# A change to a kernel

A Trainium2 kernel in raw Bass. Each change is traced through the code before it is run; then its result is given, and at the end why.

## The inputs

From the reference program:

~~~python
D_MODEL = 1024
BATCH = 1
SEQ = 512
DEPTH = 2
HEAD_DIM = 64
HGRN_WIDTH = D_MODEL // 4
HGRN_HEADS = HGRN_WIDTH // HEAD_DIM
HGRN_CHUNK = 64
FOURIER_WIDTH = D_MODEL // 4
FOURIER_GROUPS = FOURIER_WIDTH // HEAD_DIM
ATTN_WIDTH = D_MODEL // 2
ATTN_HEADS = ATTN_WIDTH // HEAD_DIM
MIX_WIDTH = HGRN_WIDTH + FOURIER_WIDTH + ATTN_WIDTH
DILATED_PATTERNS = ((128, 1), (512, 4), (2048, 16))
ROPE_THETA = 10000.0
D_FF = 4 * D_MODEL
RMS_EPS = 1e-6
NEG_BIG = -1e30
IN_SPLITS = (HGRN_WIDTH, HGRN_WIDTH, HGRN_WIDTH, HGRN_WIDTH, HGRN_WIDTH, FOURIER_WIDTH, ATTN_WIDTH, ATTN_WIDTH, ATTN_WIDTH)
IN_WIDTH = sum(IN_SPLITS)
SPLIT_POINTS = [sum(IN_SPLITS[:i + 1]) for i in range(len(IN_SPLITS) - 1)]
DEPTH_2 = 1
RW_HEADS = 8
RW_HEAD_DIM = 64
RW_DIM = RW_HEADS * RW_HEAD_DIM
W_LORA = 64
A_LORA = 64
G_LORA = 128
GN_EPS = 64e-5
MLA_HEADS = 8
QK_NOPE = 64
QK_ROPE = 32
V_HEAD = 64
Q_LORA = 384
KV_LORA = 256
Q_BLOCK = 128
N_GROUPS = 4
EXPERTS_PER_GROUP = 8
TOP_K = 2
def setup_inputs(seed=0):
    out = dict(first_inputs(seed))
    for name, value in second_inputs(seed + 1).items():
        if name != "x":
            out[name + "_2"] = value
    return out
def setup_inputs(seed=0):
    import zlib
    import numpy as np
    out = dict(_drawn_inputs(seed))
    spreads = {}
    factors = {'rw_w_up_2': 18.456,
     'rw_a0_2': 2.843,
     'rw_gn_w_2': 21.872,
     'rw_gn_b_2': 25.311,
     'mla_g_qa_2': 8.0,
     'mla_g_kva_2': 5.657,
     'moe_b_group_2': 19.603,
     'moe_b_router_2': 28.003,
     'final_norm_g_2': 7.765,
     'rw_k_k_2': 3.56,
     'rw_k_a_2': 4.042,
     'ffn_norm_g_2': 6.005}
    for name, (base, spread) in spreads.items():
        noise = np.random.default_rng([zlib.crc32(name.encode()), seed]).standard_normal(out[name].shape)
        drawn = base * np.exp(spread * noise) if base else spread * noise
        out[name] = __import__('jax').numpy.asarray(drawn.astype(out[name].dtype))
    for name, factor in factors.items():
        out[name] = (out[name] * factor).astype(out[name].dtype)
    return out
~~~

## The kernel

This version passes the check below. Parts that the changes do not touch are left out, as marked.

~~~python
from contextlib import ExitStack
import numpy as np
import concourse.bass as bass
from concourse import mybir
F32 = mybir.dt.float32
F32R = mybir.dt.float32r
I32 = mybir.dt.int32
U8 = mybir.dt.uint8
U32 = mybir.dt.uint32
ALU = mybir.AluOpType
ACT = mybir.ActivationFunctionType
AX_X = mybir.AxisListType.X
ADD, SUB, MUL, MAX, MIN = ALU.add, ALU.subtract, ALU.mult, ALU.max, ALU.min
S = 512
D = 1024
SLOT = 2048
# ... lines 17 to 30 stand in the diff
VO = {}
_n = 0
# ... lines 33 to 38 left out
class Book:
    def __init__(self, nc, ctx):
        self.nc, self.ctx = nc, ctx
        self.handles, self.values, self.count = {}, {}, {}
        self.counting = True
    def begin(self):
        self.counting, self.count = False, {}
# ... lines 46 to 49 left out
    def at(self, name, *key):
        return (self.handle(name), 0) if self.counting else (self.handles[name], self.values[name, key])
    def did(self, name, *key, by=1):
        n = self.count[name] = self.count.get(name, 0) + by
        if self.counting:
            assert (name, key) not in self.values, (name, key)
            self.values[name, key] = n
        assert self.values[name, key] == n, (name, key)
        return self.handle(name), by
    def sent(self, name, *key):
        return self.did(name, *key, by=16)
    def last(self, name):
        return self.handle(name), self.count.get(name, 0)
    def mark(self, name, *key):
        self.values[name, key] = self.count[name]
# ... lines 65 to 74 left out
class Eng:
    def __init__(self, raw):
        self.raw, self.seen = raw, {}
    def wait_ge(self, sem, value):
        if value > self.seen.get(sem.name, 0):
            self.seen[sem.name] = value
            self.raw.wait_ge(sem, value)
    def mm(self, o, l, r, start=True, stop=True):
        return self.raw.matmul(o, l, r, start=start, stop=stop)
    def tr(self, o, i, ident):
        return self.raw.matmul(o, i, ident, is_transpose=True, start=True, stop=True)
    def act(self, o, i, f, scale=1.0, bias=None, accum=None):
        if bias is None and accum is None:
            return self.raw.activation(o, i, f, scale=scale)
        if accum is None:
            return self.raw.activation(o, i, f, scale=scale, bias=bias)
        return self.raw.activation(o, i, f, scale=scale, bias=bias, accum_out=accum)
    def tt(self, o, a, b, op):
        return self.raw.tensor_tensor(o, a, b, op)
    def ts(self, o, a, s1, s2, op0, op1=None):
        if op1 is None:
            return self.raw.tensor_scalar(o, a, s1, None, op0)
        return self.raw.tensor_scalar(o, a, s1, s2, op0, op1)
    def stt(self, o, a, s, b, op0, op1):
        return self.raw.scalar_tensor_tensor(o, a, s, b, op0, op1)
    def cp(self, o, a):
        return self.raw.tensor_copy(o, a)
    def recip(self, o, a):
        return self.raw.reciprocal(o, a)
# ... lines 104 to 107 left out
    def red(self, o, a, op):
        return self.raw.tensor_reduce(o, a, AX_X, op)
# ... lines 110 to 113 left out
    def dma(self, o, i):
        return self.raw.dma_start(o, i)
# ... lines 116 to 121 left out
class Arena:
    def __init__(self, A, lo, hi):
        self.A, self.lo, self.hi = A, lo, hi
    def take(self, n):
        assert self.lo + n <= self.hi, (self.lo, n, self.hi)
        self.lo += n
        return self.A[:, self.lo - n:self.lo]
    def last(self, n):
        self.hi -= n
        assert self.lo <= self.hi
        return self.A[:, self.hi:self.hi + n]
def bcast(ap, axis, n):
    a = ap.unsqueeze(axis)
    shape = list(a.shape)
    shape[axis] = n
    return a.broadcast_to(shape)
def t3(ap, n):
    return ap.rearrange("p (a b) -> p a b", a=n)
# ... lines 140 to 143 left out
        for _ in streams[c]:
            pass
class Lin:
    def __init__(self, n, chunks, kind, to=None, j=0, ly=0):
        self.n, self.chunks, self.kind, self.to, self.j, self.ly = n, chunks, kind, to, j, ly
def build(nc, I, out):
    ctx = ExitStack()
    with ctx:
        P = Book(nc, ctx)
        at, did, sent, last, mark = P.at, P.did, P.sent, P.last, P.mark
        def sb(stack, name, n, dt=F32):
            return stack.enter_context(nc.sbuf_tensor(name, [128, n], dt))
        C, V, M8 = sb(ctx, "C", NC32), sb(ctx, "V", NV), sb(ctx, "M8", 14 * 128, U8)
        X, TAB = sb(ctx, "X", 8 * S), sb(ctx, "TAB", 2 * S)
        raw = sb(ctx, "raw", NRAW * SLOT)
        small, RSb = sb(ctx, "small", 384), sb(ctx, "RS", S)
        RS = RSb[:, :]
# ... lines 161 to 164 left out
        HH, HL = sb(fast, "HH", 8 * S, F32R), sb(fast, "HL", 8 * S, F32R)
# ... lines 166 to 175 left out
        for i in range(2):
            with ExitStack() as st:
                R_ffn.append(sb(st, f"R_ffn{i}", 32 * S, F32R))
                with ExitStack() as inner:
                    S_op.append(sb(inner, f"S_op{i}", 6 * S))
                R_op.append(sb(st, f"R_op{i}", 16 * S, F32R))
# ... lines 182 to 188 stand in the diff
        def v(name, i=0, n=1):
            o, w = VO[name]
            return V[:, o + i:o + i + n]
        def bk(i):
            return psum[:, i, :]
        ident = c("ident")
        Xt, HHt, HLt = t3(X[:, :], 8), t3(HH[:, :], 8), t3(HL[:, :], 8)
        eps, gneps = small[:, 0:1], small[:, 2:3]
        rcol = small[:, 232:236]
# ... lines 198 to 204 left out
        def chunk(src, kind="split"):
# ... lines 206 to 210 left out
        def lin(src, kind, to=None, j=0, ly=0):
            lins.append(Lin(len(lins), [chunk(x) for x in src], kind, to, j, ly))
            return lins[-1]
        def slot(n):
            return raw[:, n % NRAW * SLOT:(n % NRAW + 1) * SLOT]
# ... lines 216 to 218 left out
        class Mix:
            pass
# ... lines 221 to 271 left out
                f.half.append((up, down))
            return m
# ... lines 274 to 279 stand in the diff
        s2.yrw = t3(ar.take(4 * S), 4)
        s2.tmp = ar.last(2 * S)
        s2.keep = [s2.tmp[:, 0:S], s2.tmp[:, S:2 * S]]
        rw_at = ar.lo
        s2.sgd = ar.take(S)
        s2.Z = t3(ar.take(12 * S), 12)
        s2.zr, s2.zk, s2.zv = s2.Z[:, 0:4], s2.Z[:, 4:8], s2.Z[:, 8:12]
        s2.aa, s2.kkv = t3(ar.take(4 * S), 4), t3(ar.take(4 * S), 4)
        keep_at = ar.lo
        s2.cb = [ar.take(S + 1) for _ in range(2)]
        s2.df = [ar.take(S) for _ in range(2)]
        s2.zwa = ar.take(S)
        s2.wa, s2.gu = ar.last(S), ar.last(S)
        Bw, E1, E2 = ar.take(4 * 516), ar.take(4 * 516), ar.take(4 * 516)
        s2.Bw, s2.E1, s2.E2 = Bw, E1, E2
        s2.B3, s2.E13, s2.E23 = (x.rearrange("p (g j) -> p g j", j=129) for x in (Bw, E1, E2))
        s2.midc, s2.e_in, s2.e_out, s2.e_all = (small[:, 160 + 16 * i:176 + 16 * i] for i in range(4))
        ar.lo = keep_at
        s2.tok = [ar.take(S) for _ in range(3)]
        s2.G = [{n: ar.take(S) for n in ("AT", "X", "XT", "T1", "ak", "rb", "rk")} for _ in range(2)]
        s2.rhs, s2.sa = ar.take(S), ar.take(S)
        St, S0 = ar.take(256), ar.take(256)
        s2.St, s2.St3, s2.S03, s2.tmp256 = St, t3(St, 4), t3(S0, 4), s2.rhs[:, 0:256]
        s2.tab = [Bw[:, i * S:(i + 1) * S] for i in range(4)]
        ar.lo = keep_at
        s2.gn = [[ar.take(S) for _ in range(4)] for _ in range(2)]
        ar = Arena(A_sec, rw_at, NA)
        s2.ymla = t3(ar.take(4 * S), 4)
        mrg_at = ar.lo
        s2.qd, s2.kvd, s2.kr = t3(ar.take(3 * S), 3), t3(ar.take(2 * S), 2), ar.take(S)
        s2.lat = [s2.qd[:, i, :] for i in range(3)] + [s2.kvd[:, 0, :], s2.kvd[:, 1, :], s2.kr]
        s2.scratch, s2.rs1 = ar.take(2 * S), ar.take(S)
        s2.gb = ar.last(16 * S).rearrange("p (a b) -> p a b", a=16)
        s2.qn, s2.qr = t3(ar.take(4 * S), 4), t3(ar.take(2 * S), 2)
        s2.kn, s2.vt = t3(ar.take(4 * S), 4), t3(ar.take(4 * S), 4)
        s2.rt = ar.take(S)
        s2.Sb = [s2.scratch[:, 0:S], s2.scratch[:, S:2 * S], s2.rs1, s2.rt]
        s2.PT = [s2.qd[:, i, :] for i in range(3)] + [s2.kvd[:, 0, :]]
        s2.ms, s2.rs, s2.ris = (ar.take(32) for _ in range(3))
        ar = Arena(A_sec, mrg_at, NA)
        s2.tb, s2.tb2 = [ar.take(S) for _ in range(4)], [ar.take(S) for _ in range(2)]
        s2.sq2 = ar.take(2 * S)
        W2 = I["w_in2"]
        s2.shift = [lin([W2[j, 0]], "shift", j=j) for j in range(7)]
        s2.gates = [lin([W2[7 + j, 0]], "keep", ACT.Copy, j) for j in range(3)]
        s2.gates += [lin([W2[10 + j, 0]], "keep", ACT.Sigmoid, 3 + j) for j in range(8)]
        s2.qn_c, s2.qr_c, s2.kv_c = chunk(I["qn_up"], "raw"), chunk(I["qr_up"], "raw"), chunk(I["kv_up"], "raw")
        s2.wb_c = [[chunk(I["wb"][b, j], "raw") for b in range(2)] for j in range(2)]
        s2.out = [lin([I["w_out2"][j, 0]], "res", (s2.sq2, 5), j) for j in range(4)]
        s2.wr_c = chunk(I["wr"], "raw")
# ... lines 330 to 351 left out
        def dve_lo(e, u):
            if u < len(units):
                n, h = units[u]
                e.wait_ge(*at("w_hi", u))
                hi, lo = unit(u)
# ... lines 357 to 431 left out
        def act_made(e, l):
            for m in range(2):
# ... lines 434 to 454 left out
                elif l.kind == "hid":
                    f, half = l.to
                    t = 2 * l.j + m
                    e.wait_ge(*at("ffn_dve", l.ly, half, "sq", t))
                    e.act(f.hh[:, t, :], f.rl[m], ACT.Copy).then_inc(*did("ffn_act", l.ly, half, "hi", t))
                elif l.kind == "res" and l.to[1] is not None:
                    act_next(e, l, m)
        def act_next(e, l, m):
            sq, n = l.to
# ... lines 464 to 471 stand in the diff
            e.act(o, Xt[:, i, :], ACT.Square).then_inc(*did("nrm_act", n, "sq", i))
            if n == 3:
                if i >= 3:
                    e.wait_ge(*at("nrm_pool", "mix", "add", i - 2))
                o = s2.sum if i == 0 else s2.sq[m]
                e.act(o, Xt[:, i, :], ACT.Square, v("fn1", i)).then_inc(*did("nrm_act", "mix", "sq", i))
        def following(n, i):
            if n in (0, 2):
# ... lines 480 to 486 stand in the diff
            for m in range(2):
                ps = bank_of(l, m)
                if l.kind in ("rows", "copy"):
                    continue
                e.wait_ge(*at("lin_mm", l.n, m))
# ... lines 492 to 518 left out
            for m in range(2):
# ... lines 520 to 534 left out
                elif l.kind == "shift":
                    i, cb = 2 * l.j + m, s2.cb[m]
                    dst = s2.Z[:, i, :] if i < 12 else (s2.zwa if i == 12 else s2.sgd)
# ... lines 538 to 543 left out
            if l.kind == "hid":
                f, half = l.to
                for m in range(2):
                    t = 2 * l.j + m
                    e.wait_ge(*at("ffn_act", l.ly, half, "hi", t))
                    e.tt(f.hl[:, t, :], f.rl[m], f.hh[:, t, :].bitcast(F32), SUB).then_inc(
# ... lines 550 to 556 stand in the diff
            if l.kind == "res" and l.to[1] is not None:
                sq, n = l.to
                for m in range(2):
                    i = 2 * l.j + m
                    if 0 < i < 6:
                        e.wait_ge(*at("nrm_act", n, "sq", i))
                        if i > 1:
                            e.wait_ge(*at("nrm_pool", n, "add", i - 1))
# ... lines 565 to 591 left out
        def pe_sum8(e, n, tmp):
            for i in range(8):
                e.wait_ge(*at("nrm_act", n, "sq", i))
                e.mm(bk(7), c("ones"), tmp[:, i % 2 * S:(i % 2 + 1) * S], i == 0, i == 7).then_inc(
                    *did("nrm_pe", n, "sum", i))
        def act_square8(e, n, tmp):
            for i in range(8):
                if i >= 2:
                    e.wait_ge(*at("nrm_pe", n, "sum", i - 2))
                e.act(tmp[:, i % 2 * S:(i % 2 + 1) * S], Xt[:, i, :], ACT.Square).then_inc(*did("nrm_act", n, "sq", i))
            e.wait_ge(*at("nrm_pe", n, "sum", 7))
            e.act(RS, bk(7), ACT.Sqrt, 1.0 / D, eps).then_inc(*did("nrm_act", n, "root"))
        def pe_sum(e, n, sq):
            e.wait_ge(*at("nrm_pool", n, "add", 5))
            e.mm(bk(7), c("ones"), RS, True, False)
            e.wait_ge(*at("nrm_act", n, "sq", 6))
            e.mm(bk(7), c("ones"), sq[:, 0:S], False, False)
            e.wait_ge(*at("nrm_act", n, "sq", 7))
            e.mm(bk(7), c("ones"), sq[:, S:2 * S], False, True).then_inc(*did("nrm_pe", n, "sum"))
        def act_root(e, n):
            act_to(e, RS, n)
        def dve_inverse(e, n):
            e.wait_ge(*at("nrm_act", n, "root"))
            e.recip(RS, RS).then_inc(*did("nrm_dve", n, "rs"))
# ... lines 616 to 656 left out
            def next(self):
                self.n += 1
                return self.n - 1, bk(self.banks[(self.n - 1) % len(self.banks)])
# ... lines 660 to 667 left out
        def read(sem, turn, n):
            READER[turn.name, n] = sem
            return did(sem, turn.name, n)
        def halves(ap, l, second, lo=0):
# ... lines 672 to 764 left out
        def rec_act(e, x):
# ... lines 766 to 771 left out
            for dr in range(2):
# ... lines 773 to 779 left out
                fl = (x.B3[:, dr * 8:dr * 8 + 8, 1:129], x.B3[:, dr * 8:dr * 8 + 8, 0:128])
# ... lines 781 to 854 left out
        def rec_dve(e, x):
# ... lines 856 to 865 left out
            for dr in range(2):
# ... lines 867 to 910 left out
                fl = (Bd[:, :, 1:129], Bd[:, :, 0:128])
# ... lines 912 to 1081 left out
        def col(x, p, hh):
# ... lines 1083 to 1219 left out
        def rw_pe(e):
            turn = Turn(RW, "rw")
            def bank():
                e.wait_ge(*freed(turn))
                return turn.next()[1]
# ... lines 1225 to 1568 left out
        def ml_pe(e):
            turn = Turn(ML, "ml")
            def bank():
                e.wait_ge(*freed(turn))
                return turn.next()[1]
# ... lines 1574 to 1704 left out
        def mrg_dve(e):
            e.wait_ge(*at("kg"))
            for i in range(4):
                j, b = divmod(i, 2)
                for m in range(4):
# ... lines 1710 to 1718 left out
                    e.tt(s2.tb2[m % 2], o, s2.gb[:, 8 + 4 * j + m, :], MUL).then_inc(*did("mrg_dve", i, m))
                    e.wait_ge(*last("mrg_dve"))
                    e.tt(s2.tb[m], s2.tb[m], s2.tb2[m % 2], ADD).then_inc(*did("mrg_dve", "add", 4 * j + m))
                    e.wait_ge(*at("mrg_act", "hi", 4 * j + m))
                    e.tt(HLt[:, 4 * j + m, :], s2.tb[m], HHt[:, 4 * j + m, :].bitcast(F32), SUB).then_inc(
                        *did("mrg_dve", "lo", 4 * j + m))
        def mrg_act(e):
# ... lines 1726 to 1761 stand in the diff
        XW.append(("dn", 31, 0))
        XN = {key: n for n, key in enumerate(XW)}
# ... lines 1764 to 1766 left out
        def sp_expert(e, n):
            kind, x, j = XW[n]
            if n >= NEXP:
                k0, x0, j0 = XW[n - NEXP]
                e.wait_ge(*at("mo_pe", k0, x0))
            src = I["w_gu"][x, j] if kind == "up" else I["w_dn"][x]
            e.dma(RX[:, n % NEXP * SLOT:(n % NEXP + 1) * SLOT], src).then_inc(*sent(f"x{n % NEXP}", *XW[n]))
        MO = tuple(range(8))
        def mo_pe(e):
            turn = Turn(MO, "mo")
# ... lines 1777 to 1791 stand in the diff
                    for f in range(4):
                        t = e.tr(b[:, f * 128:(f + 1) * 128], mo.H[:, f2 * 4 + f, k * 128:(k + 1) * 128], ident)
                    t.then_inc(*did("mo_pe", "row", k, f2))
            b = bank()
# ... lines 1796 to 1812 stand in the diff
                    b = bank()
                    for f in range(4):
                        t = e.tr(b[:, f * 128:(f + 1) * 128], mo.Xg[x % NB][:, (f2 * 4 + f) * 128:(f2 * 4 + f + 1) * 128], ident)
                    t.then_inc(*did("mo_pe", "xt", x, f2))
# ... lines 1817 to 1829 left out
            for x in range(32):
# ... lines 1831 to 1838 left out
                t.then_inc(*did("mo_pe", "up", x))
                if x < 31:
# ... lines 1841 to 1846 stand in the diff
                    t = e.tr(b[:, k * 128:(k + 1) * 128], mo.hu[x % 2][:, k * 128:(k + 1) * 128], ident)
# ... lines 1848 to 1877 stand in the diff
                n, b = turn.next()
                turn.next()
                e.wait_ge(*at("mo_pe", "xt", x, 0))
                if x >= 2:
                    e.wait_ge(*at("mo_pe", "up", x - 2))
                e.act(mo.XT[x % 2][:, 0:4, :], t3(b, 4), ACT.Copy).then_inc(*read("mo_act", turn, n))
# ... lines 1884 to 1895 left out
            for x in range(32):
                n, b = turn.next()
                e.wait_ge(*at("mo_pe", "up", x))
                if x >= 2:
                    e.wait_ge(*at("mo_dve", "hu", x - 2))
                e.act(mo.sg[x % 2], b[:, 0:256], ACT.Sigmoid).then_inc(*did("mo_act", "sg", x))
                if x < 31:
# ... lines 1903 to 1908 stand in the diff
                    e.wait_ge(*at("mo_pe", "dn", x - 2))
                e.act(mo.hT[x % 2], b[:, 0:256], ACT.Copy).then_inc(*read("mo_act", turn, n))
# ... lines 1911 to 1916 stand in the diff
                    e.wait_ge(*at("hd"))
                    e.wait_ge(*at("mo_dve", "idx"))
                if x >= NB:
                    e.wait_ge(*at("mo_pe", "xt", x - NB, 1))
                e.gather(mo.Xg[x % NB], hdram, mo.idx[:, x:x + 1]).then_inc(*sent(f"g{x % NB}", x))
            def scatter(x):
                e.wait_ge(*at("mo_act", "y", x))
# ... lines 1924 to 1934 left out
        def mo_dve(e):
            turn = Turn(MO, "mo")
            def step(ins, *key):
                ins.then_inc(*did("mo_dve", *key))
                e.wait_ge(*last("mo_dve"))
            def b4(x, n):
                return bcast(x, 2, n)
            def one_hot(key, dst, src, top, tmp, n):
                step(e.red(top, src, MAX), key, 0)
                step(e.tt(tmp, src, b4(top, n), ALU.is_equal), key, 1)
# ... lines 1945 to 2003 stand in the diff
                step(e.tt(mo.ne, mo.ne, mo.tw, ADD), "ne", lim)
            step(e.scan(mo.uc, c("ones")[:, 0:32], mo.ne), "uc")
            e.tt(mo.ux, mo.uc, mo.ne, SUB)
# ... lines 2007 to 2024 left out
            for x in range(32):
                n, b = turn.next()
                e.wait_ge(*at("mo_act", "sg", x))
                if x >= 2:
                    e.wait_ge(*at("mo_pe", "ht", x - 2))
                step(e.tt(mo.hu[x % 2], b[:, 0:256], mo.sg[x % 2], MUL), "hu0", x)
                e.tt(mo.hu[x % 2], mo.hu[x % 2], b[:, 256:512], MUL).then_inc(*read("mo_dve", turn, n))
                mark("mo_dve", "hu", x)
                if x < 31:
# ... lines 2034 to 2051 stand in the diff
        def inner(e):
            x = Eng(e.raw)
            x.seen = dict(e.seen)
            return x
        def ov_dve(e0):
# ... lines 2057 to 2059 left out
            with e0.raw.If(many > 0):
                e = inner(e0)
                def step(ins, *key):
                    ins.then_inc(*did("ov_dve", *key))
                    e.wait_ge(*last("ov_dve"))
                for j in range(7):
# ... lines 2066 to 2080 left out
                    for i, (o, src) in enumerate(((ov.pos, mo.pm), (ov.g, mo.G), (ov.r, mo.dst))):
                        step(e.tt(ov.tj, src, bcast(ov.sel, 1, 4), MUL), j, 12, i)
                        step(e.red(o, ov.tj, ADD), j, 13, i)
                    step(e.ts(ov.pos, ov.pos, ov.offs, None, ADD), j, 14)
# ... lines 2085 to 2091 stand in the diff
                    e.cp(mo.gsl[:, 0:1], bk(0)[:, 2:3]).then_inc(*did("ov_dve", j, "ix"))
                    e.wait_ge(*at("ov_pe", j, "xt"))
# ... lines 2094 to 2106 left out
        def ov_pe(e0):
            many = over(e0)
            with e0.raw.If(many > 0):
                e = inner(e0)
# ... lines 2111 to 2117 stand in the diff
                    for f in range(8):
                        t = e.tr(bk(f // 4)[:, f % 4 * 128:f % 4 * 128 + 128], mo.Xg[0][:, f * 128:(f + 1) * 128], ident)
# ... lines 2120 to 2162 left out
        def sp_program(e):
# ... lines 2164 to 2167 left out
            for n in range(2, len(chunks)):
                if n == s2.kv_c:
                    sp_second(e)
                if n == s2.shift[4].chunks[0]:
                    e.wait_ge(*at("nrm_act", 3, "root"))
                    e.dma(s2.wa, I["wa_up"]).then_inc(*sent("wa"))
                    e.dma(s2.gu, I["g_up"]).then_inc(*sent("gu"))
# ... lines 2175 to 2182 stand in the diff
                e.wait_ge(*at("mo_act", "row", k))
                e.dma(hdram[k * 128:(k + 1) * 128, :], mo.htok[:, k, :]).then_inc(*sent("hd", k))
# ... lines 2185 to 2187 left out
            for x in (31, 30, 29):
                e.wait_ge(*at(f"y{x % NB}", x))
# ... lines 2190 to 2199 stand in the diff
                e.dma(kept[2 * l.j + m], s2.keep[m]).then_inc(*sent(f"kept{m}", l.j))
        def sp_second(e):
# ... lines 2202 to 2214 left out
        def act_program(e):
# ... lines 2216 to 2224 left out
            sq = mixes[0].scratch
# ... lines 2226 to 2238 left out
            def positions():
                e.wait_ge(*at("nrm_dve", 3, "x", 7))
                e.dma(s2.tab[0].bitcast(I32), I["pos2"].partition_broadcast(128)).then_inc(*sent("pos", 32))
# ... lines 2242 to 2244 left out
            weave(RWKV, c=rw_act(e), g=act_lins(e, s2.gates))
            run(ml_act(e))
# ... lines 2247 to 2257 stand in the diff
            e.tt(lm, lbv[:, 0, :], lbv[:, 1, :], MAX).then_inc(*did("set_dve", "lm"))
            e.wait_ge(*last("set_dve"))
            e.tt(le0, lbv[:, 0, :], lm, SUB)
            e.tt(le1, lbv[:, 1, :], lm, SUB).then_inc(*did("set_dve", "le"))
# ... lines 2262 to 2294 left out
            weave(RWKV, c=rw_dve(e), g=dve_lins(e, s2.gates))
            run(ml_dve(e))
# ... lines 2297 to 2308 stand in the diff
            for i in range(1, 6):
                e.wait_ge(*at("nrm_act", -1, "sq", i))
                if i > 1:
                    e.wait_ge(*at("nrm_pool", -1, "add", i - 1))
                e.tt(RS, RS, mixes[0].scratch[:, i % 2 * S:(i % 2 + 1) * S], ADD).then_inc(*did("nrm_pool", -1, "add", i))
# ... lines 2314 to 2323 left out
        def pe_program(e):
# ... lines 2325 to 2333 left out
            run(ml_pe(e))
# ... lines 2335 to 2343 stand in the diff
        block = ctx.enter_context(nc.Block())
# ... lines 2345 to 2360 left out
def constants():
    f = np.float32
    C = np.zeros((128, NC32), f)
    def put(name, x):
        o, w = CO[name]
        C[:, o:o + w] = x
# ... lines 2367 to 2370 left out
    for name, w in (("rot64", 64), ("rot32", 32)):
        R = np.zeros((128, 128))
# ... lines 2373 to 2385 left out
    count = (delta <= 64) * 1.0 + ((delta <= 256) & (delta % 4 == 0)) + (delta % 16 == 0)
# ... lines 2387 to 2391 left out
    put("invf64", np.tile(iv, 4)[:, None])
    iv = (f(10000.0) ** (-np.arange(0, 32, 2, dtype=f) / f(32))).astype(f)
    put("invf32", np.tile(iv, 8)[:, None])
    put("iota", 32.0 - np.arange(32)[None])
# ... lines 2396 to 2401 stand in the diff
        m = same & ((i[:, None] >> l) % 2 == 0) & ((i[None] >> l) % 2 == 1)
# ... lines 2403 to 2415 left out
def layout(inp):
# ... lines 2417 to 2449 left out
    for k, x in vec.items():
# ... lines 2451 to 2456 stand in the diff
    from concourse.bass_utils import run_bass_kernel_spmd as _run
    nc = _bacc.Bacc("TRN2", target_bir_lowering=False, num_devices=1)
# ... lines 2459 to 2465 stand in the diff
~~~

## The check

Each version is built for the chip and then run in the instruction-level simulator with its race detector on. The run must end, and the outputs must be finite and agree with the reference within bounds. A version can fail by a data race, a semaphore race, a deadlock, NaN or inf, wrong values, a read of memory that it has not written, or a refusal by the build. The simulator fills memory that was never written with NaN and refuses most reads of bytes that still belong to an earlier tile.

## Change 1, to the kernel above

~~~diff
--- before.py
+++ after.py
@@ -17,14 +17,15 @@
 UNIT = 1024
 NRAW = 2
 NUNIT = 3
-NEXP = 7
+NEXP = 9
+NMOE = 21300
 BIG = 1.0e30
 MAGIC = 12582912.0
 CO = {}
 _n = 0
 for _name, _w in (("ident", 128), ("ones", 128), ("ones64", 128), ("rot64", 128), ("rot32", 128),
                   ("cd", 128), ("sd", 128), ("tmask", 896), ("causal", 512), ("strict", 128),
-                  ("incl", 128), ("invf64", 1), ("invf32", 1), ("iota", 32), ("io128", 128), ("tok", 4), ("tok2", 4)):
+                  ("incl", 128), ("invf64", 1), ("invf32", 1), ("iota", 32), ("io128", 128), ("tok", 4), ("tok2", 4), ("tok3", 4)):
     CO[_name] = (_n, _w)
     _n += _w
 NC32 = _n
@@ -182,7 +183,7 @@
         A_sec = phase("second", NA)[0]
         fast.close()
         with ExitStack() as st:
-            A_moe, RX = sb(st, "A_moe", 24000), sb(st, "ring_moe", NEXP * SLOT)
+            A_moe, RX = sb(st, "A_moe", NMOE), sb(st, "ring_moe", NEXP * SLOT)
         def c(name):
             o, w = CO[name]
             return C[:, o:o + w]
@@ -274,6 +275,7 @@
         mixes = [mix_memory(ly) for ly in range(2)]
         mixes[0].before, mixes[1].before = mixes[0].scratch, mixes[0].ffn.scratch
         s2 = Mix()
+        mo = Mix()
         s2.sum, s2.r1 = (S_op[1][:, i * S:(i + 1) * S] for i in (2, 5))
         s2.sq = [S_op[1][:, i * S:(i + 1) * S] for i in (3, 4)]
         ar = Arena(A_sec, 0, NA)
@@ -464,8 +466,7 @@
             i = 2 * l.j + m
             e.wait_ge(*at("lin_dve", "ps", l.n, m))
             hi, _, w = following(n, i)
-            if hi is not None:
-                e.act(hi, Xt[:, i, :], ACT.Copy, w).then_inc(*did("nrm_act", n, "hi", i))
+            e.act(hi, Xt[:, i, :], ACT.Copy, w).then_inc(*did("nrm_act", n, "hi", i))
             if i in (3, 4, 5, 6, 7):
                 e.wait_ge(*at("nrm_pool", n, "add", i - 2))
             o = RS if i == 0 else sq[:, m * S:(m + 1) * S]
@@ -480,7 +481,7 @@
                 f = mixes[n // 2].ffn
                 return f.oh[:, i, :], f.ol[:, i, :], v(f"mn{n // 2}", i)
             if n == 5:
-                return None, None, None
+                return mo.H[:, i, :], None, v("ffg", i)
             return HHt[:, i, :], HLt[:, i, :], both[:, i:i + 1] if n == 3 else v(f"an{(n + 1) // 2}", i)
         def dve_made(e, l):
             norm = 2 * l.ly if l.kind == "hid" else 3 if l.kind in ("shift", "keep") else 2 * l.ly - 1
@@ -550,7 +551,7 @@
                         *did("ffn_dve", l.ly, half, "lo", t))
         def dve_next(e, n, i):
             hi, lo, w = following(n, i)
-            if hi is not None:
+            if lo is not None:
                 e.wait_ge(*at("nrm_act", n, "hi", i))
                 e.stt(lo, Xt[:, i, :], w, hi.bitcast(F32), MUL, SUB).then_inc(*did("nrm_dve", n, "lo", i))
         def pool_made(e, l):
@@ -1726,36 +1727,41 @@
             for i in range(8):
                 e.wait_ge(*at("mrg_dve", "add", i))
                 e.act(HHt[:, i, :], s2.tb[i % 4], ACT.Copy).then_inc(*did("mrg_act", "hi", i))
-        mo = Mix()
-        ar = Arena(A_moe, 0, 24000)
-        mo.H = t3(ar.take(8 * S), 8)
-        mo.lg, mo.bb = t3(ar.take(144), 4), ar.take(36)
-        mo.gl, mo.fl, mo.pen = t3(ar.take(16), 4), t3(ar.take(128), 4), t3(ar.take(16), 4)
-        mo.cand, mo.oh1, mo.oh2, mo.G = (t3(ar.take(128), 4) for _ in range(4))
-        mo.cg = t3(ar.take(16), 4)
-        mo.mx, mo.gm, mo.gs, mo.m1, mo.m2, mo.ee, mo.g1, mo.g2 = (ar.take(4) for _ in range(8))
+        NB = 3
+        ar = Arena(A_moe, 0, 14336)
         mo.htok = t3(ar.take(4 * D), 4)
-        mo.Mk, mo.pm, mo.dst = (t3(ar.take(128), 4) for _ in range(3))
-        mo.tab = ar.take(4 * 96).rearrange("p (k e r) -> p k e r", k=4, r=3)
-        mo.cnt, mo.ne, mo.uc, mo.ux, mo.tw = (ar.take(32) for _ in range(5))
-        mo.flag = small[:, 250:251].bitcast(U32)
-        mo.Pm = [ar.take(S) for _ in range(2)]
-        mo.idx, mo.dix, mo.gsl = ar.take(32).bitcast(U32), ar.take(32).bitcast(U32), ar.take(32)
-        NB = 3
         mo.Xg = [ar.take(D) for _ in range(NB)]
         mo.XT = [t3(ar.take(D), 8) for _ in range(2)]
         mo.sg, mo.hu, mo.hT = ([ar.take(256) for _ in range(2)] for _ in range(3))
         mo.Y = [ar.take(D) for _ in range(NB)]
+        ar = Arena(A_moe, 14336, NMOE)
+        mo.H = t3(ar.take(8 * S), 8)
+        mo.Xr = [A_moe[:, 14336 + k * D:14336 + (k + 1) * D] for k in range(4)]
+        mo.lg, mo.bb = t3(ar.take(144), 4), ar.take(36)
+        mo.gl, mo.fl, mo.gx, mo.pen = mo.lg[:, :, 0:4], mo.lg[:, :, 4:36], t3(ar.take(16), 4), t3(ar.take(16), 4)
+        mo.cand, mo.oh1, mo.oh2, mo.G = (t3(ar.take(128), 4) for _ in range(4))
+        mo.cg = t3(ar.take(16), 4)
+        mo.mx, mo.gm, mo.gs, mo.m1, mo.m2, mo.ee, mo.g1, mo.g2 = (ar.take(4) for _ in range(8))
+        mo.Mk, mo.pm, mo.dst, mo.t1, mo.t2 = (t3(ar.take(128), 4) for _ in range(5))
+        mo.r1, mo.r2, mo.root = (ar.take(4) for _ in range(3))
+        mo.R = [ar.take(4 * 96).rearrange("p (k e r) -> p k e r", k=4, r=3) for _ in range(2)]
+        mo.cnt, mo.ne, mo.uc, mo.ux, mo.tw = (ar.take(32) for _ in range(5))
+        mo.flag = small[:, 250:251].bitcast(U32)
+        mo.idx, mo.dix, mo.gsl = ar.take(32).bitcast(U32), ar.take(32).bitcast(U32), ar.take(32)
         ov = Mix()
         ov.sel, ov.pos, ov.g, ov.r = ar.take(32), ar.take(4), ar.take(4), ar.take(4)
         ov.offs, ov.ex, ov.tj = ar.take(1), ar.take(1), t3(ar.take(128), 4)
         ov.tab = ar.take(12).rearrange("p (k r) -> p k r", k=4)
         ov.wix, ov.ix = ar.take(3).bitcast(U32), ar.take(2).bitcast(U32)
+        mo.ss, mo.rr = ar.take(4), ar.take(4)
+        mo.P = [mo.Y[0][:, 0:S], mo.Y[0][:, S:2 * S]]
         gu_rows = I["w_gu"].rearrange("e j p n -> (e j p) n")
         dn_rows = I["w_dn"].rearrange("e p n -> (e p) n")
-        ar = Arena(A_moe, 0, 24000)
+        mo.fing = raw[:, (s2.wr_c + 1) % NRAW * SLOT:(s2.wr_c + 1) % NRAW * SLOT + D]
+        ar = Arena(A_moe, 0, 14336)
         mo.Y2 = [ar.take(2 * D) for _ in range(4)]
-        mo.sq = ar.take(2 * S)
+        mo.O = [ar.take(D) for _ in range(4)]
+        mo.junk = ar.take(D)
         XW = []
         for x in range(32):
             XW += [("up", x, 0), ("up", x, 1)] + ([("dn", x - 1, 0)] if x else [])
@@ -1777,15 +1783,22 @@
             def bank():
                 e.wait_ge(*freed(turn))
                 return turn.next()[1]
+            b = bank()
+            e.wait_ge(*at("nrm_pool", 5, "add", 5))
+            e.wait_ge(*at("nrm_act", 5, "sq", 7))
+            for k in range(4):
+                for i, x in enumerate((RS, s2.sq2[:, 0:S], s2.sq2[:, S:2 * S])):
+                    t = e.mm(b[:, k:k + 1], x[:, k * 128:(k + 1) * 128], c("ones")[:, 0:1], i == 0, i == 2)
+            t.then_inc(*did("mo_pe", "sum"))
             n = s2.wr_c
             e.wait_ge(*at(f"raw{n % NRAW}", n))
+            b = bank()
+            e.wait_ge(*at("nrm_act", 5, "hi", 7))
             for tk in range(4):
-                b = bank()
                 for kt in range(8):
-                    e.wait_ge(*at("mo_dve", "h", kt))
-                    t = e.mm(b[:, 0:36], mo.H[:, kt, tk * 128:(tk + 1) * 128], slot(n)[:, kt * 36:kt * 36 + 36],
+                    t = e.mm(b[:, tk * 36:tk * 36 + 36], mo.H[:, kt, tk * 128:(tk + 1) * 128], slot(n)[:, kt * 36:kt * 36 + 36],
                              kt == 0, kt == 7)
-                t.then_inc(*did("mo_pe", "lg", tk))
+            t.then_inc(*did("mo_pe", "lg"))
             for k in range(4):
                 for f2 in range(2):
                     b = bank()
@@ -1796,17 +1809,20 @@
             e.wait_ge(*at("mo_dve", "mk"))
             for k in range(4):
                 for k2 in range(k + 1):
-                    e.mm(b[:, k * 32:(k + 1) * 32], c("ones") if k2 < k else c("strict"), mo.Mk[:, k2, :], k2 == 0, k2 == k)
-            for k in range(4):
-                t = e.mm(b[:, 128:160], c("ones"), mo.Mk[:, k, :], k == 0, k == 3)
+                    t = e.mm(b[:, k * 32:(k + 1) * 32], c("ones") if k2 < k else c("strict"), mo.Mk[:, k2, :], k2 == 0, k2 == k)
             t.then_inc(*did("mo_pe", "rank"))
             b = bank()
-            e.wait_ge(*at("mo_dve", "tab"))
-            for x in range(32):
-                e.wait_ge(*at("mo_dve", "pm", x))
+            for k in range(4):
+                t = e.mm(b[:, 0:32], c("ones"), mo.Mk[:, k, :], k == 0, k == 3)
+            t.then_inc(*did("mo_pe", "count"))
+            b = bank()
+            for i in range(2):
+                e.wait_ge(*at("mo_dve", "P", i))
+                e.wait_ge(*at("mo_dve", "R", i))
                 for k in range(4):
-                    t = e.mm(b[:, x * 3:x * 3 + 3], mo.Pm[x % 2][:, k * 128:(k + 1) * 128], mo.tab[:, k, x, :], k == 0, k == 3)
-                t.then_inc(*did("mo_pe", "list", x))
+                    t = e.mm(b[:, 0:96], mo.P[i][:, k * 128:(k + 1) * 128], mo.R[i][:, k].rearrange("p e r -> p (e r)"),
+                             i + k == 0, i + k == 4)
+            t.then_inc(*did("mo_pe", "list"))
             def turned(x):
                 e.wait_ge(*at(f"g{x % NB}", x))
                 for f2 in range(2):
@@ -1841,6 +1857,12 @@
                     turned(x + 1)
                 if x:
                     down(x - 1)
+                if 2 <= x < 10:
+                    k, f2 = divmod(x - 2, 2)
+                    b = bank()
+                    for f in range(4):
+                        t = e.tr(b[:, f * 128:(f + 1) * 128], Xt[:, f2 * 4 + f, k * 128:(k + 1) * 128], ident)
+                    t.then_inc(*did("mo_pe", "xr", k, f2))
                 b = bank()
                 e.wait_ge(*at("mo_dve", "hu", x))
                 for k in range(2):
@@ -1848,30 +1870,29 @@
                 t.then_inc(*did("mo_pe", "ht", x))
             down(31)
             ov_pe(e)
-            for k in range(4):
-                for f2 in range(2):
-                    b = bank()
-                    e.wait_ge(*at("mo_dve", "y2", k))
-                    for f in range(4):
-                        t = e.tr(b[:, f * 128:(f + 1) * 128], mo.Y2[k][:, (f2 * 4 + f) * 128:(f2 * 4 + f + 1) * 128], ident)
-                    t.then_inc(*did("mo_pe", "back", k, f2))
         def mo_act(e):
             turn = Turn(MO, "mo")
-            for tk in range(4):
-                n, b = turn.next()
-                e.wait_ge(*at("mo_pe", "lg", tk))
-                e.act(mo.lg[:, tk, :], b[:, 0:36], ACT.Copy).then_inc(*read("mo_act", turn, n))
-                mark("mo_act", "lg", tk)
-            for k in range(4):
+            n, b = turn.next()
+            e.wait_ge(*at("mo_pe", "sum"))
+            e.act(mo.root, b[:, 0:4], ACT.Sqrt, 1.0 / D, eps).then_inc(*read("mo_act", turn, n))
+            mark("mo_act", "root")
+            turn.next()
+            e.wait_ge(*at("mo_dve", "col"))
+            def rows(k):
                 for f2 in range(2):
                     n, b = turn.next()
                     e.wait_ge(*at("mo_pe", "row", k, f2))
-                    e.act(mo.htok[:, k, f2 * S:(f2 + 1) * S], b, ACT.Copy).then_inc(*read("mo_act", turn, n))
+                    e.act(mo.htok[:, k, f2 * S:(f2 + 1) * S], b, ACT.Copy, rcol[:, k:k + 1]).then_inc(*read("mo_act", turn, n))
                 mark("mo_act", "row", k)
+            rows(0)
+            rows(1)
             e.wait_ge(*at("mo_dve", "gl"))
-            e.act(mo.gl, mo.gl, ACT.Exp).then_inc(*did("mo_act", "gl"))
+            e.act(mo.gx, mo.gx, ACT.Exp).then_inc(*did("mo_act", "gl"))
+            rows(2)
+            rows(3)
             e.wait_ge(*at("mo_dve", "ee"))
             e.act(mo.ee, mo.ee, ACT.Exp).then_inc(*did("mo_act", "ee"))
+            turn.next()
             turn.next()
             turn.next()
             def turned(x):
@@ -1903,6 +1924,12 @@
                     turned(x + 1)
                 if x:
                     down(x - 1)
+                if 2 <= x < 10:
+                    k, f2 = divmod(x - 2, 2)
+                    n, b = turn.next()
+                    e.wait_ge(*at("mo_pe", "xr", k, f2))
+                    e.act(mo.Xr[k][:, f2 * S:(f2 + 1) * S], b, ACT.Copy).then_inc(*read("mo_act", turn, n))
+                    mark("mo_act", "xr", k, f2)
                 n, b = turn.next()
                 e.wait_ge(*at("mo_pe", "ht", x))
                 if x >= 2:
@@ -1911,6 +1938,13 @@
                 mark("mo_act", "ht", x)
             down(31)
             ov_act(e)
+            for k in range(4):
+                e.wait_ge(*at("mo_dve", "y2", k))
+                if k:
+                    e.wait_ge(*last("mo_act"))
+                e.act(mo.junk, mo.Y2[k][:, 0:D], ACT.Square, 1.0, 0.0, mo.ss[:, k:k + 1]).then_inc(*did("mo_act", "ss", k))
+                e.wait_ge(*last("mo_act"))
+                e.act(mo.rr[:, k:k + 1], mo.ss[:, k:k + 1], ACT.Sqrt, 1.0 / D, eps).then_inc(*did("mo_act", "rr", k))
         def mo_pool(e):
             def gather(x):
                 if x == 0:
@@ -1945,59 +1979,65 @@
                 step(e.tt(tmp, tmp, bcast(c("iota")[:, 0:n], 1, 4), MUL), key, 2)
                 step(e.red(mo.mx, tmp, MAX), key, 3)
                 step(e.tt(dst, tmp, b4(mo.mx, n), ALU.is_equal), key, 4)
-            e.wait_ge(*at("nrm_dve", 5, "rs"))
-            for i in range(8):
-                e.stt(mo.H[:, i, :], Xt[:, i, :], v("ffg", i), RS, MUL, MUL).then_inc(*did("mo_dve", "h", i))
-            for _ in range(12):
+            e.wait_ge(*at("mo_act", "root"))
+            step(e.recip(rcol, mo.root), "col")
+            turn.next()
+            n, b = turn.next()
+            e.wait_ge(*at("br"))
+            e.wait_ge(*at("mo_pe", "lg"))
+            for k in range(4):
+                t = e.stt(mo.lg[:, k, :], b[:, k * 36:k * 36 + 36], rcol[:, k:k + 1], mo.bb, MUL, ADD)
+            t.then_inc(*read("mo_dve", turn, n))
+            e.wait_ge(*last("mo_dve"))
+            for _ in range(8):
                 turn.next()
-            e.wait_ge(*at("br"))
-            e.wait_ge(*at("mo_act", "lg", 3))
-            step(e.tt(mo.lg, mo.lg, bcast(mo.bb, 1, 4), ADD), "lg")
-            e.cp(mo.gl, mo.lg[:, :, 0:4])
-            step(e.cp(mo.fl, mo.lg[:, :, 4:36]), "copy")
             one_hot("pen", mo.pen, mo.gl, mo.gm, mo.cg, 4)
-            step(e.tt(mo.gl, mo.gl, b4(mo.gm, 4), SUB), "gl")
-            e.wait_ge(*at("mo_act", "gl"))
-            step(e.red(mo.gs, mo.gl, ADD), "gs0")
-            step(e.recip(mo.gs, mo.gs), "gs")
+            e.tt(mo.gx, mo.gl, b4(mo.gm, 4), SUB).then_inc(*did("mo_dve", "gl"))
             step(e.ts(mo.pen, mo.pen, -1.0, BIG, ADD, MUL), "pn")
-            f16 = mo.fl.rearrange("p a (g e) -> p (a g) e", e=8)
-            step(e.tt(f16, f16, bcast(mo.pen.rearrange("p a g -> p (a g)"), 2, 8), ADD), "fl")
+            f16 = mo.fl.rearrange("p a (g e) -> p a g e", e=8)
+            step(e.tt(f16, f16, bcast(mo.pen, 3, 8), ADD), "fl")
             one_hot("o1", mo.oh1, mo.fl, mo.m1, mo.cand, 32)
             step(e.stt(mo.fl, mo.oh1, -BIG, mo.fl, MUL, ADD), "fl2")
             one_hot("o2", mo.oh2, mo.fl, mo.m2, mo.cand, 32)
+            e.tt(mo.Mk, mo.oh1, mo.oh2, ADD).then_inc(*did("mo_dve", "mk"))
             step(e.tt(mo.ee, mo.m2, mo.m1, SUB), "ee")
-            e.tt(mo.Mk, mo.oh1, mo.oh2, ADD).then_inc(*did("mo_dve", "mk"))
-            step(e.tt(mo.dst, mo.oh2, bcast(c("tok2"), 2, 32), ADD), "dst")
-            e.cp(mo.tab[:, :, :, 0], bcast(c("tok"), 2, 32))
-            e.cp(mo.tab[:, :, :, 1], mo.dst)
+            e.wait_ge(*at("mo_act", "gl"))
+            step(e.red(mo.gs, mo.gx, ADD), "gs0")
+            step(e.recip(mo.gs, mo.gs), "gs")
+            for i, (oh, own) in enumerate(((mo.oh1, "tok2"), (mo.oh2, "tok3"))):
+                e.tt(mo.R[i][:, :, :, 0], oh, bcast(c("tok"), 2, 32), MUL)
+                e.tt(mo.R[i][:, :, :, 1], oh, bcast(c(own), 2, 32), MUL)
             e.wait_ge(*at("mo_act", "ee"))
             step(e.ts(mo.g1, mo.ee, 1.0, None, ADD), "g1a")
             step(e.recip(mo.g1, mo.g1), "g1b")
             step(e.tt(mo.g1, mo.g1, mo.gs, MUL), "g1")
             step(e.tt(mo.g2, mo.g1, mo.ee, MUL), "g2")
-            step(e.tt(mo.G, mo.oh1, b4(mo.g1, 32), MUL), "G1")
-            step(e.tt(mo.oh2, mo.oh2, b4(mo.g2, 32), MUL), "G2")
-            step(e.tt(mo.G, mo.G, mo.oh2, ADD), "G")
-            step(e.cp(mo.tab[:, :, :, 2], mo.G), "tab")
+            e.tt(mo.R[0][:, :, :, 2], mo.oh1, b4(mo.g1, 32), MUL).then_inc(*did("mo_dve", "R", 0))
+            e.tt(mo.R[1][:, :, :, 2], mo.oh2, b4(mo.g2, 32), MUL).then_inc(*did("mo_dve", "R", 1))
             n, b = turn.next()
             e.wait_ge(*at("mo_pe", "rank"))
-            step(e.stt(mo.pm, t3(b[:, 0:128], 4), 1.0, mo.Mk, ADD, MUL), "pm1")
-            e.ts(mo.pm, mo.pm, -1.0, None, ADD)
-            e.cp(mo.cnt, b[:, 128:160]).then_inc(*read("mo_dve", turn, n))
-            e.wait_ge(*last("mo_dve"))
+            rank = t3(b[:, 0:128], 4)
+            e.tt(mo.t1, rank, mo.oh1, MUL)
+            step(e.tt(mo.t2, rank, mo.oh2, MUL), "t")
+            e.red(mo.r1, mo.t1, ADD)
+            step(e.red(mo.r2, mo.t2, ADD), "r")
+            for i, r in enumerate((mo.r1, mo.r2)):
+                e.tt(t3(mo.P[i], 4), bcast(c("io128"), 1, 4), bcast(r, 2, 128), ALU.is_equal).then_inc(*did("mo_dve", "P", i))
+            e.stt(mo.pm, rank, 1.0, mo.Mk, ADD, MUL).then_inc(*read("mo_dve", turn, n))
             n, b = turn.next()
-            for x in range(32):
-                if x >= 2:
-                    e.wait_ge(*at("mo_pe", "list", x - 2))
-                e.tt(t3(mo.Pm[x % 2], 4), bcast(c("io128"), 1, 4), bcast(mo.pm[:, :, x], 2, 128), ALU.is_equal).then_inc(
-                    *did("mo_dve", "pm", x))
+            e.wait_ge(*at("mo_pe", "count"))
+            e.cp(mo.cnt, b[:, 0:32]).then_inc(*read("mo_dve", turn, n))
+            n, b = turn.next()
             bv = b[:, 0:96].rearrange("p (e r) -> p e r", r=3)
-            e.wait_ge(*at("mo_pe", "list", 31))
+            e.wait_ge(*at("mo_pe", "list"))
             e.cp(mo.idx, bv[:, :, 0]).then_inc(*did("mo_dve", "idx"))
             e.ts(mo.dix, bv[:, :, 1], 4096.0, None, ADD)
             e.cp(mo.gsl, bv[:, :, 2]).then_inc(*read("mo_dve", turn, n))
             mark("mo_dve", "gsl")
+            e.wait_ge(*last("mo_dve"))
+            e.ts(mo.pm, mo.pm, -1.0, None, ADD)
+            e.tt(mo.dst, mo.oh2, bcast(c("tok2"), 2, 32), ADD)
+            e.tt(mo.G, mo.R[0][:, :, :, 2], mo.R[1][:, :, :, 2], ADD)
             step(e.ts(mo.ne, mo.cnt, 128.5, None, ALU.is_gt), "ne", 0)
             for lim in (256.5, 384.5):
                 step(e.ts(mo.tw, mo.cnt, lim, None, ALU.is_gt), "tw", lim)
@@ -2034,18 +2074,24 @@
                     turned(x + 1)
                 if x:
                     down(x - 1)
+                if 2 <= x < 10:
+                    turn.next()
                 turn.next()
             down(31)
             ov_dve(e)
-            for k in range(4):
-                e.wait_ge(*at(f"Y{k}"))
-                e.tt(mo.Y2[k][:, 0:D], mo.Y2[k][:, 0:D], mo.Y2[k][:, D:2 * D], ADD).then_inc(*did("mo_dve", "y2", k))
-                for f2 in range(2):
-                    n, b = turn.next()
-                    xo = Xt[:, f2 * 4:f2 * 4 + 4, k * 128:(k + 1) * 128]
-                    e.wait_ge(*at("mo_pe", "back", k, f2))
-                    e.tt(xo, xo, t3(b, 4), ADD).then_inc(*read("mo_dve", turn, n))
-            mark("mo_dve", "x")
+            e.wait_ge(*at("fing"))
+            for k in range(5):
+                if k < 4:
+                    y = mo.Y2[k][:, 0:D]
+                    e.wait_ge(*at(f"Y{k}"))
+                    step(e.tt(y, y, mo.Y2[k][:, D:2 * D], ADD), "y", "sum", k)
+                    e.wait_ge(*at("mo_act", "xr", k, 1))
+                    e.tt(y, y, mo.Xr[k], ADD).then_inc(*did("mo_dve", "y2", k))
+                if k:
+                    r = mo.rr[:, k - 1:k]
+                    e.wait_ge(*at("mo_act", "rr", k - 1))
+                    step(e.recip(r, r), "rr", k - 1)
+                    e.stt(mo.O[k - 1], mo.Y2[k - 1][:, 0:D], r, mo.fing, MUL, MUL).then_inc(*did("mo_dve", "out", k - 1))
         def over(e):
             e.wait_ge(*at("mo_dve", "flag"))
             return e.raw.value_load(mo.flag[0:1, 0:1], min_val=0, max_val=7)
@@ -2085,7 +2131,7 @@
                     e.cp(ov.tab[:, :, 0], c("tok"))
                     e.cp(ov.tab[:, :, 1], ov.r)
                     e.cp(ov.tab[:, :, 2], ov.g)
-                    step(e.tt(t3(mo.Pm[0], 4), bcast(c("io128"), 1, 4), bcast(ov.pos, 2, 128), ALU.is_equal), j, "pm")
+                    step(e.tt(t3(mo.P[0], 4), bcast(c("io128"), 1, 4), bcast(ov.pos, 2, 128), ALU.is_equal), j, "pm")
                     e.wait_ge(*at("ov_pe", j, "ix"))
                     e.cp(ov.ix[:, 0:1], bk(0)[:, 0:1])
                     e.ts(ov.ix[:, 1:2], bk(0)[:, 1:2], 4096.0, None, ADD)
@@ -2111,7 +2157,7 @@
                 for j in range(7):
                     e.wait_ge(*at("ov_dve", j, "pm"))
                     for k in range(4):
-                        t = e.mm(bk(0)[:, 0:3], mo.Pm[0][:, k * 128:(k + 1) * 128], ov.tab[:, k, :], k == 0, k == 3)
+                        t = e.mm(bk(0)[:, 0:3], mo.P[0][:, k * 128:(k + 1) * 128], ov.tab[:, k, :], k == 0, k == 3)
                     t.then_inc(*did("ov_pe", j, "ix"))
                     e.wait_ge(*at("ov_dve", j, "ix"))
                     e.wait_ge(*at("ov_in", j, 3))
@@ -2175,8 +2221,7 @@
                 sp_chunk(e, n)
                 if n < s2.kv_c and n - 3 in lin_of_chunk and lin_of_chunk[n - 3].kind == "keep":
                     sp_keep(e, lin_of_chunk[n - 3])
-            e.wait_ge(*at("lin_mm", s2.out[-1].n, 1))
-            e.wait_ge(*at("nrm_pe", 5, "sum"))
+            e.wait_ge(*at("mrg_dve", "lo", 7))
             for n in range(NEXP):
                 sp_expert(e, n)
             for k in range(4):
@@ -2190,10 +2235,10 @@
             ov_sp(e)
             for k in range(4):
                 e.dma(mo.Y2[k], ydram[k * 256:(k + 1) * 256, :].rearrange("(p r) n -> p (r n)", r=2)).then_inc(*sent(f"Y{k}"))
-            for i in range(8):
-                e.wait_ge(*at("mo_dve", "out", i))
-                e.dma(out[i * 128:(i + 1) * 128, :], Xt[:, i, :]).then_inc(*sent("out", i))
-            e.wait_ge(*at("out", 7))
+            for k in range(4):
+                e.wait_ge(*at("mo_dve", "out", k))
+                e.dma(out[k * 128:(k + 1) * 128, :], mo.O[k]).then_inc(*sent("out", k))
+            e.wait_ge(*at("out", 3))
         def sp_keep(e, l):
             for m in range(2):
                 e.wait_ge(*(at("lin_dve", "ps", l.n, m) if l.to == ACT.Copy else at("lin_act", "keep", l.n, m)))
@@ -2247,11 +2292,9 @@
             mrg_act(e)
             first_units(e, s2.out[0], act_hi)
             run(act_lins(e, s2.out))
-            act_root(e, 5)
+            e.dma(mo.fing, I["fing"].partition_broadcast(128)).then_inc(*sent("fing"))
             e.dma(mo.bb, I["br"].partition_broadcast(128)).then_inc(*sent("br"))
             mo_act(e)
-            e.wait_ge(*at("mo_dve", "x"))
-            act_square8(e, "fin", mo.sq)
         def dve_program(e):
             e.wait_ge(*at("vec"))
             e.tt(both, v("fn1", 0, 8), v("mixg", 0, 8), MUL)
@@ -2297,12 +2340,7 @@
             mrg_dve(e)
             first_units(e, s2.out[0], dve_lo)
             run(dve_lins(e, s2.out))
-            dve_inverse(e, 5)
             mo_dve(e)
-            dve_inverse(e, "fin")
-            e.wait_ge(*at("nrm_dve", "fin", "rs"))
-            for i in range(8):
-                e.stt(Xt[:, i, :], Xt[:, i, :], v("fing", i), RS, MUL, MUL).then_inc(*did("mo_dve", "out", i))
         def pool_program(e):
             e.fill(eps, 1e-6)
             e.fill(gneps, 64e-5).then_inc(*did("set_pool", "eps"))
@@ -2335,9 +2373,7 @@
             mrg_pe(e)
             e.wait_ge(*at("mrg_dve", 2, 3))
             run(pe_lins(e, s2.out))
-            pe_sum(e, 5, s2.sq2)
             mo_pe(e)
-            pe_sum8(e, "fin", mo.sq)
         for program in (sp_program, act_program, dve_program, pool_program, pe_program):
             program(Eng(Blank()))
         P.begin()
@@ -2396,6 +2432,7 @@
     put("io128", i[None])
     put("tok", i[:, None] + 128 * np.arange(4)[None])
     put("tok2", 2 * (i[:, None] + 128 * np.arange(4)[None]) - 4096)
+    put("tok3", 2 * (i[:, None] + 128 * np.arange(4)[None]) - 4095)
     M = np.zeros((128, 14, 128), f)
     for l in range(7):
         same = (i[:, None] >> (l + 1)) == (i[None] >> (l + 1))
@@ -2451,6 +2488,7 @@
         o, w = VO[k]
         Vv[:, o:o + w] = cols(x)
     a["vecs"] = Vv
+    a["fing"] = np.ascontiguousarray(g["final_norm_g_2"])
     return a
 def kernel(**inputs):
     import concourse.bacc as _bacc
@@ -2459,7 +2497,7 @@
     arrays = layout(inputs)
     I = {k: nc.dram_tensor("in_" + k, a.shape, mybir.dt.from_np(a.dtype), kind="ExternalInput").ap()
          for k, a in arrays.items()}
-    out = nc.dram_tensor("out_0", (D, S), F32, kind="ExternalOutput").ap()
+    out = nc.dram_tensor("out_0", (S, D), F32, kind="ExternalOutput").ap()
     build(nc, I, out)
     r = _run(nc, [{"in_" + k: a for k, a in arrays.items()}], core_ids=[0])
-    return np.ascontiguousarray(r.results[0]["out_0"].T)[None]
+    return r.results[0]["out_0"][None]
~~~

### Trace

1. The diff, hunk by hunk.
 - `NEXP` 7→9, `NMOE = 21300`, constant `tok3` (4 columns).
 - `A_moe` 24000→21300 floats; `ring_moe` 14336→18432 floats, starting right after it.
 - `mo` is created early. `following(5, i)` returns `mo.H[:, i, :]`, so `act_next` writes `mo.H` during the out projection; `dve_next` skips when `lo` is None.
 - The `mo` layout splits into [0, 14336) and [14336, 21300). `mo.P` aliases `mo.Y[0]`, `mo.Xr` aliases `mo.H`, and `mo.fing` sits in a raw slot.
 - `mo_pe`/`mo_act`/`mo_dve`: column sums, one logits bank, a separate count bank, two one-hot lists, X transposes at trips 2 to 9, and the final norm by token.
 - `sp_program`: the two waits ahead of the ring loads become `at("mrg_dve", "lo", 7)`; output goes from `mo.O`.
 - The programs lose `act_root(e, 5)`, `dve_inverse(e, 5)`, `pe_sum(e, 5, s2.sq2)` and the "fin" norm. `out_0` becomes (S, D).

2. Arena sums. First arena: `htok` 4096, `Xg` 3072, `XT` 2048, `sg`/`hu`/`hT` 1536, `Y` 3072, in all 13824 ≤ 14336. Second: `H` 4096; `lg`, `bb`, `gx`, `pen` 212; four of 128, 512; `cg` 16; eight of 4, 32; five of 128, 640; `r1`, `r2`, `root` 12; `R` 768; five of 32, 160; three of 32, 96; `ov` 44+130+12+5; `ss`, `rr` 8. The total is 6743 ≤ 6964. Third: 8192+4096+1024 = 13312. All asserts hold.

3. Total space. `C` is 2734 floats = 10936 bytes. With `M8` 1792, `X` 16384, `TAB` 4096, `raw` 16384, `small` 1536 and `RS` 2048 that is 53176 bytes. `A_moe` plus ring is 39732 floats = 158928 bytes. The sum is 212104 plus 4·NV. The Trainium skill's SBUF page gives about 208 KiB usable, leaving about 700 bytes, or some 180 columns of `V`. NV and any allocation in lines 161 to 164 are left out, so this stays unresolved, with no visible overflow.

4. Turn counts. PE takes sum 0, logits 1, rows 2 to 9, rank 10, count 11, list 12. ACT reads 0, skips 1, reads 2 to 9 in `rows`, and skips three. DVE skips 0, reads 1, skips eight, then reads 10, 11 and 12. In the expert loop all three add one turn for `2 <= x < 10`. The streams agree on banks.

5. Sums in one bank: do four groups in bank 0 disturb one another? Column k's three matmuls run with start at i=0 and finish before column k+1 starts. The PSUM page says start clears bits and not data, and no finished column is accumulated again. The logits groups are sequential in the same way. Closed.

6. `mo.fing` lands in slot `(wr_c + 1) % 2`, the slot of chunk `wr_c - 1`, the last out chunk. ACT issues it after `run(act_lins(e, s2.out))`, whose `act_next` waits `at("lin_dve", "ps", l.n, m)`; that follows `lin_mm` and so the weight split. `wr` itself is in the other slot. Closed.

7. `mo.P[i]` in `Y[0]`: ACT writes `Y[0]` in `down`, only after the first gather, which needs `idx`, which DVE makes after `at("mo_pe", "list")`. Closed. `mo.Xr` over `mo.H`: `xr` is read by ACT after PE transposes that come behind every `row` transpose and logits matmul in PE order; the TensorE page gives matmul completion in program order. Closed.

8. What lived before in the moe region? `A_moe` is allocated after `fast.close()`, so it starts where `fast` started. `fast` holds `HH` and `HL`, 8·512 floats each, 8192. The unit buffers are in left-out lines; `NUNIT = 3`, `UNIT = 1024`, with a hi and a lo each, give 6144, and 8192+6144 = 14336. That is exactly the new split point, although the first arena itself needs only 13824. So `A_sec` is taken to begin at float 14336 of the region.

9. `mo.H` at [14336, 18432) is then `A_sec` [0, 4096): `s2.yrw` (4·S from 0) and `s2.ymla` (4·S from `rw_at` = 2048). Are they dead when `act_next` writes `hi`? Their use is in the merge, on PE ahead of the out matmuls, and `act_next` waits for `lin_dve` of an out result. The remaining out matmuls read `HH`, `HL` and units below 14336. Closed. The router scratch from 18432 lies on `s2.tb` and `s2.tb2`, dead by then.

10. Now the ring. `mrg_at` is 4096. From it the last arena takes `tb` 4·512 [4096, 6144), `tb2` 2·512 [6144, 7168), then `s2.sq2 = ar.take(2 * S)` [7168, 8192). In the region `sq2` is [21504, 22528). `ring_moe` starts at 21300, so its slot 0 is [21300, 23348). In the passing code it started at 24000, above `sq2`. Slot 0 now covers the whole of `sq2`, with the tail of `tb2[1]`.

11. Does a wait keep slot 0's load off `sq2`? The old lines were `e.wait_ge(*at("lin_mm", s2.out[-1].n, 1))` and `e.wait_ge(*at("nrm_pe", 5, "sum"))`. The second waited until the sum matmuls had read `sq2`. The new line is only `e.wait_ge(*at("mrg_dve", "lo", 7))`, the last merge step on DVE, before the out projection finishes. It covers `tb2` and `gb`. In `sp_expert`, n = 0 adds no wait, since the wait is under `if n >= NEXP`.

12. Who uses `sq2` after that wait? The out projection is `lin(..., "res", (s2.sq2, 5), j)`. For i = 1, m = 1, ACT squares into `sq[:, S:2 * S]`; for i = 2 into `sq[:, 0:S]`; and so on to i = 7. The norm's adds read these for i up to 5, and `mo_pe` reads `s2.sq2[:, 0:S]` and `s2.sq2[:, S:2 * S]` after `at("nrm_act", 5, "sq", 7)`.

13. Could the SP's earlier chunk loads give the order? The last chunk, `wr_c`, reuses the raw slot of chunk `wr_c - 2`, out's third. Releasing that slot needs its weights split, which with three units in flight needs earlier out matmuls. It does not need the last out results (i = 6, 7), their squares, or the sum. So `e.dma(RX[:, 0:SLOT], ...)` can be issued while ACT still writes `sq2` and before PE reads it. In this kernel this load is ordered with ACT and PE only through semaphores, and none connects these.

14. Consequence: expert 0's first weights overwrite the squares of tiles 6 and 7, or the squares overwrite the weights. Either would also bend values, but the unordered accesses come first. The placement rests on the inferred 14336. A `fast` region above that would put live units under `mo.H`, and only one below 13108 floats would free `sq2` from slot 0.

15. Remaining places. `mo.O` [8192, 12288) covers `XT`, `sg`/`hu`/`hT`, `Y[0]` and part of `Y[1]`; it is written after the `Y{k}` loads, which SP issues after waiting `y` of 31, 30 and 29. `mo.junk` is written by ACT with a wait on its own last count. `mo.ss` reaches the next ACT instruction through `last("mo_act")`. These close.

16. Weighing: the one fault found is the ring's slot 0 load against `s2.sq2`, unordered on every schedule because the removed `nrm_pe` wait has no successor. The unproven space total ranks below it. The forecast is a data race in SBUF between an expert weight load and the squares of norm 5.

Verdict before the run: it fails with a data race (chance of passing: 14 in 100).

### Result

The version failed with a data race.

~~~text
RaceCondition: Single-core race (core 0)
WRITE(ring_moe) without proper synchronization with prior op READ(A_second) which is Pool instruction #98, but this WRITE is only synchronized with Pool instructions through #97. The current op is SDMA packets on HWDGE queue of SP (qSPDynamicHW) engines 0,1,2,3,4,5,6,7,8,9,10,11,12,13,14,15 (#184 on engine 0).
Prior Instruction I-2973 :  PL TensorTensor wait:S[s_nrm_act]>=98 out=[dt.float32@RS_set:[[512, 128], [1, 512]]] in=[dt.float32@RS_set:[[512, 128], [1, 512]], dt.float32@A_second_set+7680:[[25344, 128], [1, 512]]] op=AluOpType.add  update:S[s_nrm_pool]++1
Current Instruction I-392 :  SP DMACopy wait:S[s_mrg_dve]>=32 out=[dt.float32@ring_moe_set:[[18432, 128], [1, 2048]]] in=[dt.float32@in_w_gu_set:[[2048, 128], [1, 2048]]] queue=qSPDynamicHW mode=Copy oob_is_err=True cce_op=AluOpType.bypass single_packet=False ant_dge_precooked=True  update:S[s_x0]+=16
~~~

## Trying a fix

Steps 10 to 14 found this fault. I-392 is `sp_expert` for n = 0, waiting only `s_mrg_dve` >= 32; Pool's I-2973 adds the half of `s2.sq2` at `A_second_set+7680`. Slot 0 must wait for `at("mo_pe", "sum")`; slots 1 to 8 start above `sq2` and can stay early.

~~~diff
--- before.py
+++ after.py
@@ -2223,6 +2223,8 @@
                     sp_keep(e, lin_of_chunk[n - 3])
             e.wait_ge(*at("mrg_dve", "lo", 7))
-            for n in range(NEXP):
+            for n in range(1, NEXP):
                 sp_expert(e, n)
+            e.wait_ge(*at("mo_pe", "sum"))
+            sp_expert(e, 0)
             for k in range(4):
                 e.wait_ge(*at("mo_act", "row", k))
~~~

The `sum` increment follows the last matmul read of `sq2`, after waits on the Pool adds and ACT squares, so slot 0 is ordered behind all of them. Each slot has its own semaphore, so issuing slot 0 last keeps every count. PE needs no expert weight before `sum`, so no cycle arises. The main risk is a later fault in the new router or final norm, or an unordered older use under slots 1 to 8, in left-out lines. Chance of passing: 72 in 100.

The patched version passed the check.

The pass confirms that ordering slot 0 behind the sum removes the race and leaves none that the check reports; it was not run on a chip. The patch cures the fault and gives up only the early load of slot 0. "Slot 0 must wait" is too strong: placing `s2.sq2` off slot 0, with its new neighbours checked, is another place to mend. That slots 1 to 8 clear `sq2` rests on the inferred 14336.

## Why change 1 failed

The deciding rule rests on the Trainium skill's DMA page: the DMA engines do not wait on semaphores, and any wait is made by the issuing sequencer. A load that must come after another engine's accesses to the same bytes therefore needs its issuer to wait on a semaphore that follows those accesses. Before the change two things protected `s2.sq2`: the ring began at 24000, above it, and `e.wait_ge(*at("nrm_pe", 5, "sum"))` held the loads behind its last read.

A chip could be harmed (not run): weights could land over squares still to be added.

The trace in hindsight. The forecast was right. Steps 10 and 11 decided it: `sq2` under slot 0 and the `nrm_pe` wait gone.

Step 14's "the squares of tiles 6 and 7" is too narrow: the reported reader is a Pool add, which takes tiles 1 to 5 only; PE reads 6 and 7. Step 12 had listed those adds. Step 14's "only one below 13108 floats would free `sq2` from slot 0" is also not exact: a start of 16180 or more would lift `sq2` off slot 0 too, though onto slot 1.

Step 15's "covers `XT`" is false: `mo.O` starts at 8192 and `XT` is [7168, 9216), so it covers `XT[1]` only.

Step 8's 14336 was inferred from left-out unit buffers; the reported overlap fits it. Step 13 also rested on left-out release lines. Step 3's open space doubt is settled: the kernel was built and ran. The check of the patched version reported no second fault.

Step 7's "Closed" for `mo.P` is too wide: `ov_dve` also writes `mo.P[0]`, now over `mo.Y[0]`, in its `If` block. What orders that write behind the scatters of `mo.Y[0]` stands in left-out lines, and the printed text does not show whether the check's inputs enter the block.

To carry over. When a region's boundary moves down or a wait before a load is removed, lay the old phase's buffers against the new addresses, and check that each load is ordered behind the last read and the last write of every buffer now underneath it.
